# A change to a kernel

A Trainium2 kernel in raw Bass. Each change is traced through the code before it is run; then its result is given, and at the end why.

## The inputs

From the reference program:

~~~python
D_MODEL = 1024
BATCH = 1
SEQ = 1024
DEPTH = 1
DEC_BATCH = 8
DEC_SEQ = 4
PAST_LEN = 256
PAGE_SIZE = 128
HEAD_DIM = 64
W_FOX = D_MODEL // 4
W_NSA = D_MODEL // 4
W_HG = D_MODEL // 2
H_FOX = W_FOX // HEAD_DIM
H_NSA = W_NSA // HEAD_DIM
DK_HG = 128
DV_HG = 128
H_HG = W_HG // DV_HG
N_NSA_BRANCH_KV = 6
P_IN = 3 * W_FOX + H_FOX + W_NSA + N_NSA_BRANCH_KV * HEAD_DIM + 3 * H_NSA + 2 * H_HG * DK_HG + 2 * W_HG
Q_BLOCK = 128
FOX_FGATE_BIAS = 4.0
CMP_LEN = 32
CMP_STRIDE = 16
CMP_HIDDEN = 128
SLC_LEN = 64
SLC_TOPN = 16
N_LOCAL_FORCED = 2
WINDOW = 512
N_BUCKETS = 32
MAX_DIST = 128
HG_CHUNK = 64
N_EXPERTS = 16
N_GROUPS = 4
E_PER_GROUP = N_EXPERTS // N_GROUPS
TOPK = 2
D_EXPERT = 256
ALPHA = (2 * DEPTH) ** 0.25
BETA = (8 * DEPTH) ** -0.25
EPS = 1e-5
NEG = -1e30
BIG = 1e30
TINY = 1e-30
F32 = jnp.float32
kernel_name = 'hybrid_fox_nsa_hgrn2_grouped_moe_step'
~~~

The reference program's inputs, by name, type and shape:

~~~text
x_prompt: float32 [1, 1024, 1024]
x_sample: float32 [8, 4, 1024]
cache_fox_kv: float32 [1, 20, 128, 2, 4, 64]
cache_fox_logf: float32 [1, 20, 128, 4]
cache_nsa_kv: float32 [1, 20, 128, 4, 64]
state_nsa_win: float32 [1, 8, 256, 2, 64]
state_hgrn: float32 [1, 8, 4, 128, 128]
page_table: int32 [8, 2]
ln_in_g: float32 [1024]
ln_in_b: float32 [1024]
w_in: float32 [1, 1024, 3472]
b_in: float32 [1, 3472]
hg_lb_logits: float32 [1, 512]
hg_norm_g: float32 [1, 128]
nsa_cmp_w1: float32 [1, 2, 32, 64, 128]
nsa_cmp_w2: float32 [1, 2, 128, 64]
nsa_cmp_pe: float32 [1, 2, 32, 64]
rel_bias_table: float32 [32, 4]
w_out: float32 [1, 1024, 1024]
ln1_g: float32 [1, 1024]
ln1_b: float32 [1, 1024]
router_w: float32 [1024, 16]
router_bias: float32 [16]
exp_w1: float32 [1, 16, 1024, 256]
exp_w3: float32 [1, 16, 1024, 256]
exp_w2: float32 [1, 16, 256, 1024]
ln2_g: float32 [1, 1024]
ln2_b: float32 [1, 1024]
~~~

## The kernel

This version passes the check below. Parts that the changes do not touch are left out, as marked.

~~~python
import math
from contextlib import ExitStack
import numpy as np
import concourse.bass as bass
from concourse import mybir
F32 = mybir.dt.float32
I32 = mybir.dt.int32
ALU = mybir.AluOpType
ACT = mybir.ActivationFunctionType
AXX = mybir.AxisListType.X
P = 128
D = 1024
NC = D // P
# ... lines 14 to 22 left out
NE, FE = 16, 256
HR = 64
HALVES = NE + (2 * NTOK - NE) // HR
SEG = HALVES // 4
TILES = HALVES // 2
SLOTS = HALVES * HR
NLIM = -(-NTOK // HR)
assert HALVES == 4 * SEG
# ... lines 31 to 56 left out
def shape_constants():
    parts, at = [], 0
# ... lines 59 to 66 left out
    put("ident", np.eye(P))
# ... lines 68 to 95 left out
    put("limits", np.tile(np.where(np.arange(NLIM) > 0, np.arange(NLIM) * float(HR), -1.0), (P, 1)))
# ... lines 97 to 104 left out
    for n, m_ in enumerate(LEVELS):
# ... lines 106 to 121 left out
        self.sems, self.count, self.at = {}, {}, {}
# ... lines 123 to 133 left out
class Engine:
# ... lines 135 to 138 left out
    def at(self, event):
        key, n = self.ev.known[event] if self.ev.known else ("counting", 1)
        return self.ev.sem(key), n
# ... lines 142 to 144 left out
        self.last = self.key
# ... lines 146 to 148 left out
    def free(self, ring):
        n, depth = self.jobs.get(ring, -1) + 1, len(self.banks[ring])
        return self.at(("drained", ring, n - depth) if n >= depth else "ident_in")
    def emptied(self, ring):
        return self.at(("drained", ring, self.jobs[ring]))
    def bank(self, ring):
        n = self.jobs[ring] = self.jobs.get(ring, -1) + 1
        return self.banks[ring][n % len(self.banks[ring])]
# ... lines 157 to 168 left out
def program(nc, ctx, I, O_, known):
    ev = Events(nc, ctx, known)
    arena = ctx.enter_context(nc.sbuf_tensor("arena", [P, 53200], F32))
    banks = {r: [ctx.enter_context(nc.psum_tensor(f"{r}{n}", [P, 512], F32))[:, :] for n in range(4)] for r in ("vec", "act")}
    banks["turned"], banks["summed"] = banks["act"][0:3], banks["act"][3:4]
# ... lines 174 to 194 left out
    C = {n: consts[:, a:a + w] for n, (a, w) in CONST.items()}
    ident, ones = C["ident"], C["ones"]
# ... lines 197 to 211 left out
    tail = 53200 - 2 * 4096 - NC * NTOK
    z = Zone(tail)
    xT = z.take(NC * NTOK, NC)
    W = [z.take(4096, NC) for _ in range(2)]
    W_nkvg = Zone(z.at - 8192).take(NC * 400, NC)
# ... lines 217 to 229 left out
    lncol = zs.take(2 * NC, 2)
# ... lines 231 to 247 left out
    S = [[z.take(1024) for _ in range(2)] for _ in range(2)]
# ... lines 249 to 256 left out
    Wo = [Zone(attention_end + n * 4096).take(4096, NC) for n in (1, 0)]
    QN0 = Zone(attention_end).take(4 * SEQ, 4)
    assert attention_end + 4096 <= top
    zr = Zone(attention_end + NC * D)
    KC, VC, KCs, VCs, LFc = zr.take(64), zr.take(64), zr.take(120), zr.take(DB * 64, DB), zr.take(DB * NP * H, DB, NP)
    z = Zone(body + 4 * NTOK)
    X = z.take(NT * D, NT)
# ... lines 264 to 274 left out
    x1T = z.take(NC * NTOK, NC)
    Wgu = Zone(z.at - 4096).take(4 * NC * 512, 4, NC)
    z.take(3 * NC * 512)
    Wd = Zone(body - 4 * NTOK).take(4 * 2 * D, 4, 2)
    rbias, rw = zr.take(NE), zr.take(NC * 32, NC)
# ... lines 280 to 294 left out
    in_row, in_tile = zi.take(2 * NT * HR, 2 * NT), zi.take(2 * NT * HALVES, 2 * NT)
    zi.take(8 * TILES)
    rcmp = zi.take(HALVES * NE, HALVES)
    hid, hT = [zx.take(FE) for _ in range(2)], [zx.take(2 * P, 2) for _ in range(2)]
    eb = [zx.take(FE) for _ in range(2)]
    xg = [X[:, n, :].rearrange("p (c n) -> p c n", c=NC) for n in range(4)]
# ... lines 301 to 311 left out
    assert zx.at <= attention_end + NC * D
    zy = Zone(body + 4 * NTOK + NT * D)
    xgT = [zy.take(D, NC) for _ in range(2)]
# ... lines 315 to 320 left out
        return [(k, m, third) for m in ((1, 0, 2) if k < H else range(H)) for third in THIRDS]
    def pieces_during(h):
        p, n = pieces_of(h + 1), 7 if h < H - 1 else 8
        return p[:n], p[n:n + 1], p[n + 1:]
    w_view = I["w_in"][0].rearrange("(c p) n -> p c n", p=P)
    PAIRS = [(h, i, kinds) for h in range(H) for i in range(8) for kinds in (("fox", "slc"), ("win", "cmp"))]
    def unit_keys(kind, i):
        if kind == "cmp":
            return 0, min(8 * i + 7, NCMP), 1
        first = max(0, i - 4) if kind == "win" else 0
        return first * P, (i + 1 - first) * P, i + 1 - first
    def local_blocks(i):
        blocks = range(max(0, i - 4), i + 1)
        return [[b for b in blocks if b % 2 == odd] for odd in range(2)]
    def score_chunks(i, kinds):
        if kinds[0] == "win":
            even, odd = (len(b) * P for b in local_blocks(i))
            return [(0, a, n) for a, n in ((0, even), (even, odd)) if n] + [(1, 0, unit_keys("cmp", i)[1])] * (len(kinds) - 1)
        return [(j, a, min(512, unit_keys(kind, i)[1] - a)) for a in (0, 512) for j, kind in enumerate(kinds) if a < unit_keys(kind, i)[1]]
    def bias_pieces(h, i, kind, a, n):
        first, L, _ = unit_keys(kind, i)
        if kind == "fox":
            off = min(n, i * P - a)
            whole = [(0, off, cumf[h % 2][:, a:a + off])] if off > 0 else []
            return whole + ([(n - P, P, foxdiag[h % 2][:, i, :])] if a + n == L else [])
        if kind == "cmp":
            return [(0, n, skew(strip_s[h % 2], 896 - P * i + 31, [16, n]))]
        if kind == "win":
            blocks = local_blocks(i)[a > 0]
            return [(0, n, skew(strip_w[h % 2], WIN - P * i + blocks[0] * P, [2 * P, len(blocks)], [1, P]))]
        return [(0, n, strip_s[h % 2][:, 896 - P * i + a:896 - P * i + a + n])]
    def least(i, kind, j):
        return 3 + 4 * j + sum(len(bias_pieces(0, i, kind, a, n)) for k, a, n in score_chunks(i, (kind,)))
    def score_tiles(d):
# ... lines 355 to 361 stand in the diff
            ("x0_loaded", "x1_loaded", "gu0_a_loaded", "gu1_a_loaded", "gu2_a_loaded", "gu3_a_loaded", "gu0_b_loaded", "gu1_b_loaded", "gu2_b_loaded", "gu3_b_loaded", "gu_half", "d0_loaded", "d1_loaded", "d2_loaded", "d3_loaded", "xt_filled", "xt_by_act", "xt_by_vec", "gu_filled", "exp_done",
             "silu_steps", "hidden_done", "ht_filled", "ht_done", "dn_filled", "y_left", "y_right", "y0_stored", "y1_stored")}
    x1_rows = nc.dram_tensor("x1_rows", (NTOK, D), F32, kind="Internal").ap()
    y_rows = nc.dram_tensor("y_rows", (SLOTS, D), F32, kind="Internal").ap()
    block = ctx.enter_context(nc.Block())
    def bcast(src, n):
        return bass.AP(src.tensor, src.offset, [[0, P], [1, n]])
    def after(k, n):
        return not isinstance(k, int) or k >= n
    def at_position(stream, j):
        return bass.ds(j + stream * SEG, 1)
    def load_gate_up(e, stream, expert, part, **only):
        slot, one, rows_of = (stream + 1) % 4, bass.ds(expert, 1), slice(part * D // 2, (part + 1) * D // 2)
        chunks = slice(part * NC // 2, (part + 1) * NC // 2)
        for dst, src in ((Wgu[:, slot, chunks, 0:FE], I["exp_w1"]), (Wgu[:, slot, chunks, FE:], I["exp_w3"])):
            e.dma_start(dst, src[0, one, rows_of].rearrange("e (c p) f -> p (e c) f", p=P), **only).then_inc(msem[f"gu{stream}_{'ab'[part]}_loaded"], 16)
    def load_down(e, stream, expert, **only):
        slot, one = (stream + 1) % 4, bass.ds(expert, 1)
        e.dma_start(Wd[:, slot], I["exp_w2"][0, one].rearrange("e (c p) f -> p (e c) f", p=P), **only).then_inc(msem[f"d{stream}_loaded"], 16)
    @block.sync
    def _(e):
        E = Engine(ev, e, "sync")
        xp, xs = I["x_prompt"][0], I["x_sample"].rearrange("b t d -> (b t) d")
        e.dma_start(onehot[0:33, :], I["bucket_rows"]).then_inc(*E.moved("bucket_in"))
        for t in range(NT):
            e.dma_start(X1[:rows(t), t, :], xp[t * P:(t + 1) * P] if t < 8 else xs).then_inc(*E.moved(f"x{t}_in"))
            if t == 2:
                e.dma_start(ident, I["consts"][:, 0:P]).then_inc(*E.moved("ident_in"))
                for n, name in enumerate(("ln_in_g", "ln_in_b")):
                    e.dma_start(lncol[:, n, :], I[name].rearrange("(c p) -> p c", p=P), allow_slow_non_contiguous=True).then_inc(*E.moved("lncol_in"))
        b = I["b_in"][0]
        e.dma_start(bcol[:, 0:8], b[HQ:HQ + 1024].rearrange("(h p) -> p h", p=P), allow_slow_non_contiguous=True).then_inc(*E.moved("bcol_in"))
        e.dma_start(bcol[:, 8:12], b[HG:HG + 512].rearrange("(h p) -> p h", p=P), allow_slow_non_contiguous=True).then_inc(*E.moved("bcol_in"))
        e.dma_start(bcol[:, 12:13], I["hg_norm_g"][0].rearrange("(p a) -> p a", a=1), allow_slow_non_contiguous=True).then_inc(*E.moved("bcol_in"))
# ... lines 396 to 457 left out
        e.wait_ge(*E.at("VC ready"))
# ... lines 459 to 466 left out
        def load_wo(half, chunks):
            cols, name = slice(half * 512, half * 512 + 512), f"wo{half}_in"
            if chunks.start < 4:
                e.dma_start(Wo[half][0:64, chunks, :], wo_rows[0][:, chunks, cols]).then_inc(*E.moved(name))
                e.dma_start(Wo[half][64:128, chunks, :], wo_rows[1][:, chunks, cols]).then_inc(*E.moved(name))
            else:
                e.dma_start(Wo[half][:, chunks, :], wo_rows[2][:, chunks.start - 4:chunks.stop - 4, cols]).then_inc(*E.moved(name))
        load_wo(0, slice(0, 4))
        load_wo(0, slice(4, 8))
# ... lines 476 to 479 left out
        for h in range(2, H):
# ... lines 481 to 484 left out
            load_wo(1, slice(2 * h - 4, 2 * h - 2))
        for h in range(2, H):
            e.wait_ge(*E.at(("queries read", h)))
            load_wo(1, slice(2 * h, 2 * h + 2))
# ... lines 489 to 521 left out
        def next_gate_up(j, p):
            first, second = ((stream, expert_at(stream, j), fresh_at(stream, j)) for stream in (p, 2 + p))
            for part, read in enumerate(("gu_half", "gu_filled")):
# ... lines 525 to 535 left out
        with e.Fori(2, SEG) as j:
# ... lines 537 to 540 left out
        next_down(SEG - 1, 1)
# ... lines 542 to 547 left out
    def _(e):
        E = Engine(ev, e, "tensor")
        E.banks = banks
# ... lines 551 to 558 left out
        e.wait_ge(*E.at("ident_in"))
        def turn_normal(g):
            for t in GROUPS[g]:
                e.wait_ge(*E.at(("x normal", t)))
            for c in range(NC):
# ... lines 564 to 566 left out
                for n, t in enumerate(GROUPS[g]):
                    r = rows(t)
                    last = e.transpose(bk[:, n * P:n * P + r], X1[:r, t, c * P:(c + 1) * P], ident[:r, :r])
                last.then_inc(*E.filled(ring, ("x transposed pe", g)))
        def project(k, m, third):
# ... lines 572 to 575 left out
            for c in range(NC):
                last = mm(bk[:, 0:n], W[k % 2][:, c, m * P:(m + 1) * P], xT[:, c, a:a + n], start=c == 0, stop=c == NC - 1)
            last.then_inc(*E.filled("act", ("w_in used", k)))
        def project_values(h):
            for tiles in (range(0, 4), range(4, 8), range(8, 9)):
                e.wait_ge(*E.free("vec"))
                bk = E.bank("vec")
                for t in tiles:
                    r, o = rows(t), t % 4 * P
                    for c in range(NC):
                        last = mm(bk[:r, o:o + P], xT[:, c, t * P:t * P + r], W[h % 2][:, c, 3 * P:4 * P], start=c == 0, stop=c == NC - 1)
                last.then_inc(*E.filled("vec", ("w_in used", h)))
        def sample_tile(w, width, k):
# ... lines 589 to 591 left out
            for c in range(NC):
                for g in range(4):
                    last = mm(bk[NS * g:NS * g + NS, 0:n], xT[:, c, SEQ:], w[:, c, g * n:(g + 1) * n], start=c == 0, stop=c == NC - 1)
            last.then_inc(*E.filled("vec", ("w_in used", k)))
        def token_tile(t, w, width, k):
# ... lines 597 to 601 left out
            for c in range(NC):
                last = mm(bk[:r, 0:width], xT[:, c, t * P:t * P + r], w[:, c, 0:width], start=c == 0, stop=c == NC - 1)
# ... lines 604 to 606 left out
        for n, piece in enumerate(pieces_of(0)):
            if n < 3:
                e.wait_ge(*E.at(("xT ready", n)))
# ... lines 610 to 616 left out
        for h in range(H):
# ... lines 618 to 621 left out
            for l in range(8):
                for x in [("level q", h, l), ("level k", h, l)] if l < 7 else [("k", h), ("projected", h, 0)]:
                    e.wait_ge(*E.at(x))
                for g in range(2):
                    e.wait_ge(*E.free("vec"))
                    bk = E.bank("vec")
                    for c in range(4):
                        ch = slice((4 * g + c) * P, (4 * g + c + 1) * P)
# ... lines 630 to 639 left out
            for g in range(2):
                e.wait_ge(*E.free("act"))
                bk = E.bank("act")
                for c in range(4):
                    last = e.transpose(bk[:, c * P:(c + 1) * P], ke[:, (4 * g + c) * P:(4 * g + c + 1) * P], ident)
# ... lines 645 to 647 left out
            e.transpose(bk[:NS, 0:P], ke[:, SEQ:], ident).then_inc(*E.filled("act"))
            e.wait_ge(*E.at(("KeT", h)))
            e.wait_ge(*E.at(("V ready", h)))
# ... lines 651 to 689 left out
        def turn_keys(t):
# ... lines 691 to 693 left out
            for h in range(H):
                last = e.transpose(bk[0:64, h * P:(h + 1) * P], fkv[:, t, h * HD:(h + 1) * HD], ident)
            last.then_inc(*E.filled("act"))
        def turn_sparse_keys(t):
# ... lines 698 to 700 left out
            for n, a in enumerate((0, 64, 256 if t % 2 else 192)):
                last = e.transpose(bk[:, n * P:(n + 1) * P], nkvg[:, t, a:a + P], ident)
            last.then_inc(*E.filled("vec"))
        def turn_cached_keys(b):
            e.wait_ge(*E.free("act"))
            bk = E.bank("act")
            for n in range(4):
                last = e.transpose(bk[:, n * P:(n + 1) * P], KVT[:, b + n // NP, n % NP, :], ident)
# ... lines 709 to 716 left out
        for t in range(NT):
            token_tile(t, W_nkvg, 400, 6)
            if t == 0:
# ... lines 720 to 722 left out
                e.transpose(bk[:, 0:32], pe_sb[0:32, :], ident[0:32, 0:32]).then_inc(*E.filled("vec"))
# ... lines 724 to 764 left out
        def scores(d):
            h, i, kinds = PAIRS[d]
            for j, a, n in score_chunks(i, kinds):
# ... lines 768 to 770 left out
                s = slice(0, 64) if kind == "fox" or odd else slice(64, 128)
# ... lines 772 to 780 left out
        def transposes(d):
            h, i, kinds = PAIRS[d]
            e.wait_ge(*E.at(("probs", d)))
            for j, kind in enumerate(kinds):
                _, L, nb = unit_keys(kind, i)
                for a in range(0, nb, 4):
                    e.wait_ge(*E.free("turned"))
                    bk = E.bank("turned")
                    for c in range(min(4, nb - a)):
                        n = min(P, L)
                        last = e.transpose(bk[:n, c * P:(c + 1) * P], score_tiles(d)[j][:, (a + c) * P:(a + c) * P + n], ident)
                    last.then_inc(*E.filled("turned", ("probs turned", d)))
        def values(d):
# ... lines 794 to 804 left out
            else:
                bk = E.banks["summed"][0]
# ... lines 807 to 819 left out
        e.wait_ge(*E.at("LF ready"))
        decay_rows(0)
        E.stage("attn")
        e.wait_ge(*E.at("QT ready"))
# ... lines 824 to 827 left out
        for d in range(n + 3):
            if d == 1:
# ... lines 830 to 833 left out
                e.wait_ge(*E.at("KC ready"))
            if d == 2:
                e.wait_ge(*E.emptied("act"))
            if d == 4:
                e.wait_ge(*E.at("VC ready"))
# ... lines 839 to 852 left out
        def project_out(t, half, between=None):
            r = rows(t)
            if t == 0:
                e.wait_ge(*E.at(f"wo{half}_in"))
            e.wait_ge(*E.free("vec"))
            bk = E.bank("vec")
            for c in range(NC):
                src = oTh[:, c - 4, t * P:t * P + r] if c >= 4 else QT[:, c, t * P:t * P + r]
                last = mm(bk[:r], src, Wo[half][:, c, :], start=c == 0, stop=c == NC - 1)
# ... lines 862 to 864 left out
        def project_samples():
# ... lines 866 to 868 left out
            for c in range(NC):
                src = oTh[:, c - 4, SEQ:NTOK] if c >= 4 else oTs[:, c, :]
                for g in range(4):
                    last = mm(bk[32 * g:32 * g + 32, 0:256], src, Wo[g // 2][:, c, g % 2 * 256:g % 2 * 256 + 256], start=c == 0, stop=c == NC - 1)
            last.then_inc(*E.filled("vec"))
        def turn_sample_keys():
            e.wait_ge(*E.free("vec"))
            bk = E.bank("vec")
            for j, src in enumerate((fkv8[:NS, 0:P], fkv8[:NS, P:2 * P], nkvg8[:NS, 64:192], nkvg8[:NS, 256:384])):
                last = e.transpose(bk[:, j * NS:(j + 1) * NS], src, ident[:NS, :NS])
            last.then_inc(*E.filled("vec"))
            e.wait_ge(*E.at("sparse_keys_in"))
            for b in range(0, DB, 2):
                e.wait_ge(*E.free("act"))
                bk = E.bank("act")
                for n in range(4):
                    last = e.transpose(bk[:, n * P:(n + 1) * P], KK[:, b + n // NP, n % NP, :], ident)
                last.then_inc(*E.filled("act"))
        def turn_fox_keys():
            e.wait_ge(*E.at("fox_cache_in"))
            for b in range(DB):
                e.wait_ge(*E.free("act"))
                bk = E.bank("act")
                for c in range(2):
                    for j in range(NP):
                        last = e.transpose(bk[:, (2 * c + j) * P:(2 * c + j + 1) * P], FoxK[:, b, j, c * P:(c + 1) * P], ident)
# ... lines 895 to 912 left out
        def sample_scores():
# ... lines 914 to 916 left out
            group = lambda b: slice(32 * (b // 2), 32 * (b // 2) + 32)
# ... lines 918 to 927 left out
            for s, slot in ((slice(64, 128), 2), (slice(0, 64), 3)):
# ... lines 929 to 940 left out
        def turn_sample_probs():
            for k in range(4):
# ... lines 943 to 945 left out
                if k < 3:
                    e.transpose(bk[:, 0:P], Ss[k][:, 0:P], ident)
                    e.transpose(bk[:, P:2 * P], Ss[k][:, P:2 * P], ident)
                    last = e.transpose(bk[:NS, 2 * P:3 * P], Ss[k][:, 2 * P:SK], ident)
                else:
                    last = e.transpose(bk[:NCMPS, 0:P], Ss[k][:, 0:NCMPS], ident)
                last.then_inc(*E.filled("act"))
        def sample_values():
# ... lines 954 to 967 left out
            for bb in range(2):
                for j in (2, 0, 1):
                    n = NS if j == 2 else P
                    for k, new, old in ((1, slice(192, 256), slice(64, 128)), (2, slice(320, 384), slice(0, 64))):
# ... lines 972 to 979 left out
        def turn_sample_sums():
# ... lines 981 to 983 left out
            for n in range(4):
                last = e.transpose(bk[:, n * P:(n + 1) * P], fox_sums[:, n * P:(n + 1) * P], ident)
# ... lines 986 to 988 left out
            e.transpose(bk[:, 0:P], sparse_sums, ident).then_inc(*E.filled("vec"))
        def turn_x1(t):
            e.wait_ge(*E.at(("x1", t)))
            r = rows(t)
            for half in range(2):
                ring = "act" if half else "vec"
                e.wait_ge(*E.free(ring))
                bk = E.bank(ring)
                for c in range(4):
                    last = e.transpose(bk[:, c * P:c * P + r], X[:r, t, (4 * half + c) * P:(4 * half + c + 1) * P], ident[:r, :r])
                last.then_inc(*E.filled(ring, ("x1 read", t)))
        def route_logits(g):
# ... lines 1001 to 1008 left out
            for c in range(NC):
                o = slice(32 * (c % 4), 32 * (c % 4) + 32)
                last = mm(bk[o, 0:n], rw[:, c, :], x1T[:, c, a:a + n], start=c < 4, stop=c >= 4)
            last.then_inc(*E.filled("act"))
        def late_logits(tiles, bk):
            for t in tiles:
# ... lines 1015 to 1017 left out
                for c in range(NC):
                    o = slice(32 * (c % 4), 32 * (c % 4) + 32)
                    last = mm(bk[o, a:a + n], rw[:, c, :], x1T[:, c, t * P:t * P + n], start=c < 4, stop=c >= 4)
            return last
        def sum_logits(g):
# ... lines 1023 to 1025 left out
            for n, t in enumerate(ROUTED[g]):
# ... lines 1027 to 1048 left out
            if t == 5:
                for x in ROUTED[0]:
                    turn_x1(x)
            if t == 6:
                sum_logits(1)
        project_samples()
        project_out(7, 0)
        turn_x1(6)
        project_out(7, 1)
        turn_x1(8)
        ahead = E.jobs["act"] + 2
        e.wait_ge(*E.at(("drained", "act", ahead - len(banks["act"]))))
        late_logits((6, 8), banks["act"][ahead % len(banks["act"])])
        turn_x1(7)
        e.wait_ge(*E.free("act"))
        late_logits((7,), E.bank("act")).then_inc(*E.filled("act"))
        sum_logits(2)
        e.wait_ge(*E.at("choices"))
        e.wait_ge(*E.free("vec"))
        bk = E.bank("vec")
        n = NT * NE
        mm(bk[:, 0:n], C["before"], rm.rearrange("p t n -> p (t n)"), start=True, stop=False)
        mm(bk[:, 0:n], ones, csum[:, 0:NT, :].rearrange("p t n -> p (t n)"), start=False, stop=True)
        mm(bk[:, n:n + NE], ones, csum[:, NT, :], start=True, stop=True).then_inc(*E.filled("vec"))
        e.wait_ge(*E.free("vec"))
        bk = E.bank("vec")
        for x in range(2 * NT):
            e.wait_ge(*E.at(("rows placed", x // NT)))
            last = mm(bk[0:HR, 0:HALVES], in_row[:, x, :], in_tile[:, x, :], start=x == 0, stop=x == 2 * NT - 1)
        last.then_inc(*E.filled("vec"))
        e.wait_ge(*E.emptied("act"))
        e.wait_ge(*E.at("turns counted"))
        n = TILES * 8
        mm(order_bank[:, 0:n], C["before"], in_turn.rearrange("p k t -> p (k t)"), start=True, stop=False)
# ... lines 1083 to 1101 stand in the diff
            if after(k, 1):
                e.wait_ge(msem["hidden_done"], k)
            for part, read in enumerate(("gu_half", "gu_filled")):
                for g in range(2):
                    e.wait_ge(msem[f"gu{2 * g + p}_{'ab'[part]}_loaded"], 32 * j + 32)
                for c in range(part * NC // 2, (part + 1) * NC // 2):
                    for g in range(2):
                        o, slot = slice(HR * g, HR * g + HR), (2 * g + p + 1) % 4
                        last = mm(gu_bank[p][o], xgT[p][:, c, o], Wgu[:, slot, c, :], start=c == 0, stop=c == NC - 1)
                last.then_inc(msem[read], 1)
        def down(k, j, p):
            e.wait_ge(msem["ht_done"], k + 2)
            for g in range(2):
                e.wait_ge(msem[f"d{2 * g + p}_loaded"], 16 * j + 16)
            for half, done in enumerate(("y_left", "y_right")):
                e.wait_ge(msem[done], k + 1)
                for f in range(2):
                    for g in range(2):
                        o, slot = slice(HR * g, HR * g + HR), (2 * g + p + 1) % 4
                        last = mm(dn_bank[half][o], hT[p][:, f, o], Wd[:, slot, f, half * 512:(half + 1) * 512], start=f == 0, stop=f == 1)
                last.then_inc(msem["dn_filled"], 1)
        turn_rows(0, 0, 0)
        turn_rows(1, 1, 1)
        gate_up(0, 0, 0)
        e.wait_ge(*E.at("places known"))
        for t in range(8):
            last = mm(order_bank[:, 256:296], in_place[:, t, :], ordered[:, t].rearrange("p v n -> p (v n)"), start=t == 0, stop=t == 7)
        last.then_inc(*E.done("order known"))
        def two_tiles(i, odd):
            turn_rows(2 * i + 2, 0, 0 if odd else 2)
            turn_hidden(2 * i, 0)
            gate_up(2 * i + 1, i, 1)
            down(2 * i, i, 0)
            turn_rows(2 * i + 3, 1, 1 if odd else 3)
            turn_hidden(2 * i + 1, 1)
            gate_up(2 * i + 2, i + 1, 0)
            down(2 * i + 1, i, 1)
        two_tiles(0, False)
        with e.Fori(0, SEG // 2 - 1) as i:
            two_tiles(2 * i + 1, True)
            two_tiles(2 * i + 2, False)
        turn_hidden(TILES - 2, 0)
        gate_up(TILES - 1, SEG - 1, 1)
        down(TILES - 2, SEG - 1, 0)
        turn_hidden(TILES - 1, 1)
        down(TILES - 1, SEG - 1, 1)
    @block.scalar
    def _(e):
        E = Engine(ev, e, "scalar")
        E.banks = banks
        act = e.activation
        def roots(g):
            r = rstd[:, GROUPS[g][0]:GROUPS[g][-1] + 1]
            e.wait_ge(*E.at(("variances", "ln0", g)))
            act(r, r, ACT.Sqrt).then_inc(*E.done(("rstd", "ln0", g)))
        def turned(g, rings=("vec", "act")):
            a, n = GROUPS[g][0] * P, sum(rows(t) for t in GROUPS[g])
            for c in range(NC):
                if c == 6 and g < 2:
                    roots(g + 1)
                ring = "act" if c % 2 else "vec"
                if ring in rings:
                    e.wait_ge(*E.full(ring))
                    bk = E.job(ring)
                    act(xT[:, c, a:a + n], bk[:, 0:n], ACT.Identity, bias=lncol[:, 1, c:c + 1], scale=lncol[:, 0, c:c + 1]).then_inc(*E.drained(ring, ("xT ready", g)))
        def transposed(dst, tag, tiles=range(NT)):
            for t in tiles:
                r = rows(t)
                e.wait_ge(*E.full("act"))
                bk = E.job("act")
                e.copy(dst[:, 4:8, t * P:t * P + r], bk.rearrange("p (c n) -> p c n", c=4)[:, :, 0:r]).then_inc(*E.drained("act", tag))
        E.stage("ln0")
        e.wait_ge(*E.at(("eps", 0)))
        act(rstd[:, 0:1], eps_col, ACT.Sqrt).then_inc(*E.done("root table"))
        roots(0)
        for a in range(0, STRIPW, 512):
            n = min(512, STRIPW - a)
            e.wait_ge(*E.full("act"))
# ... lines 1180 to 1186 left out
        def projected(k, m, third):
# ... lines 1188 to 1199 left out
            last.then_inc(*E.drained("act", "QT ready"))
# ... lines 1201 to 1207 left out
        for n, piece in enumerate(pieces_of(0)):
# ... lines 1209 to 1214 left out
        for h in range(H):
# ... lines 1216 to 1220 left out
            if h == H - 1:
                e.wait_ge(*E.at("bcolq ready"))
# ... lines 1223 to 1238 left out
            for g in range(2):
                e.wait_ge(*E.full("act"))
                bk = E.job("act")
                e.copy(KeT[:, 4 * g:4 * g + 4, :], bk.rearrange("p (c n) -> p c n", c=4)).then_inc(*E.drained("act"))
            e.wait_ge(*E.full("act"))
            bk = E.job("act")
            e.copy(KeT[:NS, 8, :], bk[:NS, 0:P]).then_inc(*E.drained("act", ("KeT", h)))
            if h < H - 1:
                softplus(h + 1)
            for a, n in CHUNKS:
                e.wait_ge(*E.full("act"))
                bk = E.job("act")
                e.copy(oraw[:, a:a + n], bk[:, 0:n]).then_inc(*E.drained("act"))
# ... lines 1252 to 1265 left out
        for t in range(8):
            e.wait_ge(*E.full("act"))
            bk = E.job("act")
            e.copy(KT[0:64, :, t * P:(t + 1) * P], bk[0:64].rearrange("p (c n) -> p c n", c=4)).then_inc(*E.drained("act", "KT by act"))
        for b in range(0, DB, 2):
# ... lines 1271 to 1273 left out
            for kv in range(2):
                turned = bk[64 * kv:64 * kv + 64].rearrange("p (w r two) -> p two r w", r=8, two=2)
                for odd in range(2):
                    last = e.copy(tokens2[64 * odd:64 * odd + 64, kv, :, at:at + PAST // 8], turned[:, odd])
# ... lines 1278 to 1286 left out
        e.wait_ge(*E.at("QT ready"))
        for h in range(H):
            e.copy(QN0[0:64, h, :], QT[64:128, h, :]).then_inc(*E.done("queries copied"))
# ... lines 1290 to 1294 left out
        def compressed_keys():
            e.wait_ge(*E.full("act"))
            bk = E.job("act")
            e.copy(KC[64:128, 0:NCMP], bk[64:128, 0:NCMP]).then_inc(*E.done())
            e.copy(KCs[64:128, :], bk[64:128, NCMP:HALF_GELU]).then_inc(*E.drained("act", "KC ready"))
# ... lines 1300 to 1302 left out
        def sums(d):
# ... lines 1304 to 1306 left out
            e.copy(QT[:, h, i * P:(i + 1) * P], bk[:, 0:P]).then_inc(*E.done(("sums copied", d)))
        for it in range(n + 3):
# ... lines 1309 to 1314 left out
            if 0 <= d < n:
                h, i, kinds = PAIRS[d]
                for j, kind in enumerate(kinds):
                    _, L, nb = unit_keys(kind, i)
                    w = min(P, L)
                    for a in range(0, nb, 4):
# ... lines 1321 to 1325 left out
                        e.copy(turned_tiles(d)[j][:w, a:a + k, :], bk[:w, 0:k * P].rearrange("p (c n) -> p c n", c=k)).then_inc(*E.drained("turned", ("pt", d, j)))
            if it >= 4 and it % 2 == 0:
                sums(it - 3)
            if it < n:
                h, i, kinds = PAIRS[it]
                for j, kind in enumerate(kinds):
                    _, L, _ = unit_keys(kind, i)
# ... lines 1333 to 1342 left out
        def sparse_keys_turned():
            for b in range(0, DB, 2):
                e.wait_ge(*E.full("act"))
                bk = E.job("act")
                e.copy(KK[:, b:b + 2].rearrange("p b j n -> p (b j n)"), bk).then_inc(*E.drained("act", "sparse keys turned"))
        def fox_keys_turned():
            for b in range(DB):
                e.wait_ge(*E.full("act"))
                bk = E.job("act")
                e.copy(FoxK[:, b].rearrange("p j n -> p (j n)"), bk).then_inc(*E.drained("act", "fox keys turned"))
# ... lines 1353 to 1357 left out
        def sample_probs_turned():
            for k in range(4):
                e.wait_ge(*E.full("act"))
                bk = E.job("act")
                if k < 3:
                    e.copy(PTs[k][:, 0:2, 0:P], bk[:, 0:2 * P].rearrange("p (c n) -> p c n", c=2)).then_inc(*E.done())
                    e.copy(PTs[k][:NS, 2, 0:P], bk[:NS, 2 * P:3 * P]).then_inc(*E.drained("act"))
                else:
                    e.copy(PTs[k][:NCMPS, 0, 0:P], bk[:NCMPS, 0:P]).then_inc(*E.drained("act", "sample PT"))
        def logit_parts(g):
# ... lines 1368 to 1370 left out
            e.copy(parts[:, 0:n], bk[:, 0:n]).then_inc(*E.drained("act", ("logit parts", g)))
# ... lines 1372 to 1377 left out
            last = act(rs[:, t:t + full, :], bk[:, 0:full * NE].rearrange("p (t n) -> p t n", n=NE), ACT.Exp, scale=-1.0)
            if full < n:
                last.then_inc(*E.done())
                last = act(rs[:NS, 8, :], bk[:NS, full * NE:n * NE], ACT.Exp, scale=-1.0)
            last.then_inc(*E.drained("act", ("router exp", g)))
        def deviation_of(t):
            e.wait_ge(*E.at(("variance", "ln1", t)))
            act(rstd[:rows(t), t:t + 1], rstd[:rows(t), t:t + 1], ACT.Sqrt).then_inc(*E.done(("deviation", "ln1", t)))
        for t in SERVED[:-1]:
            if t == 1:
                sparse_keys_turned()
            if t == 2:
                fox_keys_turned()
                sample_exps()
            if t == 4:
                sample_probs_turned()
            if t == 5:
                transposed(x1T, ("x1T by act", 0), ROUTED[0])
            if t == 6:
                logit_parts(0)
                router_exp(0)
                transposed(x1T, ("x1T by act", 1), ROUTED[1])
                logit_parts(1)
                router_exp(1)
            rstd_of("ln1", t)
            if t == 8:
                transposed(x1T, ("x1T by act", 6), [6])
                act(spare[:, 0:1], eps_col, ACT.Sqrt).then_inc(*E.done())
        deviation_of(7)
        act(spare[:, 1:2], eps_col, ACT.Exp).then_inc(*E.done())
        transposed(x1T, ("x1T by act", 8), [8])
        transposed(x1T, ("x1T by act", 7), [7])
        logit_parts(2)
        router_exp(2)
        def rows_turned(k, b):
# ... lines 1413 to 1419 stand in the diff
                e.wait_ge(msem["hidden_done"], k)
# ... lines 1421 to 1427 stand in the diff
        gate_exp(0, 0)
        def deviation(n):
            r = P if n < 8 else NS
            e.wait_ge(*E.at(("variance", "ln2", n)))
            act(rstd[:r, n:n + 1], mv[:r, n, 1:2], ACT.Sqrt, bias=eps_out[:r]).then_inc(*E.done(("deviation", n)))
        def first_weighed(n):
            r, weight = (P, order_c[:, 0, n:n + 1]) if n < 8 else (NS, c12[:NS, 0, n:n + 1])
            e.wait_ge(*E.at(("gathered", n)))
            act(pair[n][0][:r], pair[n][0][:r], ACT.Copy, scale=weight).then_inc(*E.done(("first weighed", n)))
        def two_tiles(i):
            for b in range(2):
                k = 2 * i + 1 + b
                rows_turned(k + 1, b)
                hidden_turned(k - 1, b)
                if isinstance(k, int) and k >= FIRST + 3:
                    deviation(k - FIRST - 3)
                gate_exp(k, 1 - b)
                if isinstance(k, int) and k >= FIRST + 2:
                    first_weighed(k - FIRST - 2)
        two_tiles(0)
        with e.Fori(1, FIRST // 2 + 1) as i:
            two_tiles(i)
        for i in range(FIRST // 2 + 1, TILES // 2 - 1):
            two_tiles(i)
        hidden_turned(TILES - 2, 0)
        deviation(TILES - FIRST - 4)
        gate_exp(TILES - 1, 1)
        first_weighed(TILES - FIRST - 3)
        hidden_turned(TILES - 1, 1)
        deviation(TILES - FIRST - 3)
        for n in range(TILES - FIRST - 2, NT):
            first_weighed(n)
            deviation(n)
    @block.vector
    def _(e):
        E = Engine(ev, e, "vector")
        E.banks = banks
        tt, ts, stt, cp = e.tensor_tensor, e.tensor_scalar, e.scalar_tensor_tensor, e.tensor_copy
# ... lines 1466 to 1475 left out
        for g, tiles in enumerate(GROUPS):
            for t in tiles:
                r = rows(t)
                e.wait_ge(*E.at(f"x{t}_in"))
                for half in range(2):
                    e.bn_stats(stats[:r, t, 6 * half:6 * half + 6], X1[:r, t, 512 * half:512 * half + 512]).then_inc(*E.done())
# ... lines 1482 to 1508 left out
        for c in range(0, NC, 2):
# ... lines 1510 to 1525 left out
        ts(bcolq[:, 0, :], bcolq[:, 0, :], HD ** -0.5, None, ALU.mult).then_inc(*E.done("bcolq ready"))
# ... lines 1527 to 1529 left out
        for h in range(H):
# ... lines 1531 to 1557 left out
            for l in range(10):
# ... lines 1559 to 1568 left out
                if l == 1:
# ... lines 1570 to 1576 left out
                    tt(V[:NS, 8, :], bk[:NS, 0:P], b_v[:NS, h * P:(h + 1) * P], ALU.add).then_inc(*E.drained("vec", ("V ready", h)))
# ... lines 1578 to 1625 left out
        for t in range(NT):
# ... lines 1627 to 1629 left out
            if t == 8:
                for g in range(4):
                    s, o = slice(NS * g, NS * g + NS), slice(g * P, (g + 1) * P)
                    ins = tt(fkv8[:NS, o], bk[s, 0:P], b_fkv[s, o], ALU.add)
                    ins.then_inc(*(E.done() if g < 3 else E.drained("vec", ("fkv", t), "fkv ready")))
                continue
            tt(fkv[:, t, :], bk[:r], b_fkv[:r], ALU.add).then_inc(*E.drained("vec", ("fkv", t), "fkv ready"))
# ... lines 1637 to 1643 left out
        def sparse_keys_turned(t):
# ... lines 1645 to 1648 left out
            s = slice(0, 64) if t % 2 else slice(64, 128)
            cp(KW[s, t // 2 * P:(t // 2 + 1) * P], bk[s, 2 * P:3 * P]).then_inc(*E.drained("vec", "KT by vec"))
        for t in range(NT):
# ... lines 1652 to 1654 left out
            if t == 8:
                for g in range(4):
                    s, o = slice(NS * g, NS * g + NS), slice(g * 100, g * 100 + 100)
                    ins = tt(nkvg8[:NS, o], bk[s, 0:100], b_nkvg[s, o], ALU.add)
                    ins.then_inc(*(E.done() if g < 3 else E.drained("vec", ("nkvg", t), "nkvg ready")))
                sparse_keys_turned(t - 2)
                continue
            tt(nkvg[:, t, :], bk[:r, 0:400], b_nkvg[:r], ALU.add).then_inc(*E.drained("vec", ("nkvg", t), "nkvg ready"))
# ... lines 1663 to 1671 left out
        e.wait_ge(*E.at("nkvg ready"))
# ... lines 1673 to 1680 left out
        stt(LF, tmp9[:, :, 0:4], 0.0, LF, ALU.min, ALU.subtract).then_inc(*E.done("LF ready"))
# ... lines 1682 to 1684 left out
        for n, g in enumerate((1, 2, 0)):
# ... lines 1686 to 1712 left out
        def compressed_values():
# ... lines 1714 to 1718 left out
            cp(VCs[:NCMPS], bk[:NCMPS].rearrange("p (b d) -> p b d", b=DB)).then_inc(*E.drained("vec", "VC ready"))
# ... lines 1720 to 1732 left out
        def scores(d):
# ... lines 1734 to 1742 left out
            for j, a, n in score_chunks(i, kinds):
# ... lines 1744 to 1747 left out
                for x, (o, w, bias) in enumerate(pieces):
# ... lines 1749 to 1759 left out
        def normalise(d):
# ... lines 1761 to 1767 left out
            for j, kind in enumerate(kinds):
# ... lines 1769 to 1798 left out
        def sample_operands():
# ... lines 1800 to 1802 left out
            for h in range(H):
                s = slice(64 * (h % 2), 64 * (h % 2) + 64)
                q = QTs[:, h, :].rearrange("p (b q) -> p b q", q=DS)
                cp(skew(QSall[s, h // 2, :], 4 * h, [16, DB], [1, DS]), q[0:64]).then_inc(*E.done())
                for s in (slice(0, 64), slice(64, 128)):
# ... lines 1808 to 1867 left out
        def sample_outputs():
            e.wait_ge(*E.full("vec"))
            bk = E.job("vec")
            for h in range(H):
                s = slice(64 * (h % 2), 64 * (h % 2) + 64)
# ... lines 1873 to 1882 left out
        def add_residual(t, half):
            r = rows(t)
            x = X[:r, t, half * 512:(half + 1) * 512]
# ... lines 1886 to 1890 left out
            e.bn_stats(stats[:r, t, 6 * half:6 * half + 6], x).then_inc(*E.done())
        def add_sample_residual():
# ... lines 1893 to 1899 left out
            for half in range(2):
                e.bn_stats(stats[:NS, 8, 6 * half:6 * half + 6], X[:NS, 8, 512 * half:512 * half + 512]).then_inc(*E.done())
# ... lines 1902 to 1928 left out
        def route(tiles):
            o, n = slice(tiles[0], tiles[-1] + 1), len(tiles)
# ... lines 1931 to 2012 left out
        step(ts(cnt, cnt, float(HR), None, ALU.mult))
        tt(slot, bk[:, 0:NT * NE].rearrange("p (t n) -> p t n", n=NE), cnt.unsqueeze(1).to_broadcast(b3), ALU.add).then_inc(*E.drained("vec"))
        e.wait_ge(*E.own())
        for n, r in enumerate((r1, r2)):
# ... lines 2017 to 2021 left out
        for dst, whole, op, by in ((tile_of, tile_int, ALU.logical_shift_right, 6), (row_of, row_int, ALU.bitwise_and, HR - 1)):
            step(ts(whole, i18, by, None, op))
            step(cp(dst, whole))
        for n in range(2):
            x = slice(n * NT, (n + 1) * NT)
            for dst, width, at in ((in_tile, HALVES, tile_of), (in_row, HR, row_of)):
# ... lines 2028 to 2030 left out
                    step(tt(dst[:, x], dst[:, x], C["token_id"][:, x].unsqueeze(2).to_broadcast(w), ALU.mult))
            E.ev.at[("rows placed", n)] = (E.key, E.ev.count[E.key])
        e.wait_ge(*E.full("vec"))
        bk = E.job("vec")
        cp(row_token[0:HR], bk[0:HR, 0:TILES]).then_inc(*E.done())
        cp(row_token[HR:P], bk[0:HR, TILES:HALVES]).then_inc(*E.drained("vec", "row tokens"))
        e.wait_ge(*E.own())
        for n in ("hidden_done", "ht_done", "y_left", "y_right"):
            e.sem_inc(msem[n], 1)
        step(ts(over_turn, tile_of, float(SEG), 1.0 - 2 * SEG, ALU.is_ge, ALU.mult))
        step(stt(turn, tile_of, 2.0, over_turn, ALU.mult, ALU.add))
        for limit, less in ((2 * SEG, 2 * SEG + 1), (3 * SEG, 2 * SEG - 1)):
            step(ts(over_turn, tile_of, float(limit), -float(less), ALU.is_ge, ALU.mult))
            step(tt(turn, turn, over_turn, ALU.add))
        step(tt(last_turn, turn[:, 0:8], turn[:, NT:NT + 8], ALU.max))
        e.memset(marks, 1.0).then_inc(*E.done())
        e.wait_ge(*E.own())
        e.memset(skew(marks, 0, [8, TILES]), 0.0).then_inc(*E.done())
        step(ts(over_turn, tile_of, 2.0 * SEG, float(HR), ALU.is_ge, ALU.mult))
        step(stt(over_turn, turn, float(P), over_turn, ALU.mult, ALU.add))
        step(tt(turn_slot, over_turn, row_of, ALU.add))
        step(cp(i18, turn_slot))
        slots = turn_slot.rearrange("p (n t) -> p n t", n=2)
        w = [P, TILES, 8]
        step(tt(in_turn, C["iota"][:, 0:TILES].unsqueeze(2).to_broadcast(w), last_turn.unsqueeze(1).to_broadcast(w), ALU.is_equal))
        step(e.tensor_tensor_scan(upto.rearrange("p k t -> p (k t)"), marks, in_turn.rearrange("p k t -> p (k t)"), 0.0, ALU.mult, ALU.add))
        step(tt(before_it, upto, in_turn, ALU.subtract), "turns counted")
        tn = [P, HALVES, NE]
        step(tt(rcmp, cum.unsqueeze(1).to_broadcast(tn), C["iota"][:, 0:HALVES].unsqueeze(2).to_broadcast(tn), ALU.is_le))
        step(e.tensor_reduce(ek, rcmp, AXX, ALU.add))
        step(ts(ek, ek, NE - 1.0, None, ALU.min))
        step(cp(ek_int, ek))
        step(tt(change[:, 1:], ek[:, 1:], ek[:, 0:HALVES - 1], ALU.not_equal))
        step(cp(change_int[:, 1:], change[:, 1:]), "changes known")
        def rows_turned(k, b):
# ... lines 2066 to 2072 stand in the diff
            ts(eb[b], eb[b], 1.0, None, ALU.add).then_inc(msem["silu_steps"], 1)
            e.wait_ge(msem["silu_steps"], 3 * k + 1)
            e.reciprocal(eb[b], eb[b]).then_inc(msem["silu_steps"], 1)
            e.wait_ge(msem["silu_steps"], 3 * k + 2)
            tt(eb[b], eb[b], g, ALU.mult).then_inc(msem["silu_steps"], 1)
            e.wait_ge(msem["silu_steps"], 3 * k + 3)
            tt(hid[b], eb[b], u, ALU.mult).then_inc(msem["hidden_done"], 1)
        def output(k, b, buffer):
            rows_ = xg[buffer].rearrange("p c n -> p (c n)")
            if after(k, 2):
                e.wait_ge(msem[f"y{b}_stored"], 8 * k - 8 * b)
            for half, done in enumerate(("y_left", "y_right")):
                e.wait_ge(msem["dn_filled"], 2 * k + 1 + half)
                stt(ysb[b][:, half, :], rows_[:, half * 512:half * 512 + 512], ALPHA, dn_bank[half], ALU.mult, ALU.add).then_inc(msem[done], 1)
        def places():
            w = [P, TILES, 8]
            e.wait_ge(*E.at("turns summed"))
            step(cp(totals, order_bank[:, TILES * 8:TILES * 9]))
            step(e.tensor_tensor_scan(starts, ones[:, 0:TILES], totals, 0.0, ALU.mult, ALU.add))
            step(tt(starts, starts, totals, ALU.subtract))
            step(tt(before_it, order_bank[:, 0:TILES * 8].rearrange("p (k t) -> p k t", t=8), starts.unsqueeze(2).to_broadcast(w), ALU.add))
            step(tt(before_it, before_it, in_turn, ALU.mult))
            step(e.tensor_reduce(place, before_it.rearrange("p k t -> p t k"), AXX, ALU.add))
            step(cp(place_int, place))
            step(ts(tile8_int, place_int, 7, None, ALU.logical_shift_right))
            step(ts(row8_int, place_int, P - 1, None, ALU.bitwise_and))
            step(cp(place_tile, tile8_int))
            step(cp(place_row, row8_int))
            w = [P, 8, P]
            step(tt(in_place, C["iota"].unsqueeze(1).to_broadcast(w), place_row.unsqueeze(2).to_broadcast(w), ALU.is_equal))
            w = [P, 8, 8]
            for v, column in enumerate((C["token_id"], slots[:, 0], slots[:, 1], c12[:, 0], c12[:, 1])):
                step(tt(ordered[:, :, v, :], C["iota"][:, 0:8].unsqueeze(1).to_broadcast(w), place_tile.unsqueeze(2).to_broadcast(w), ALU.is_equal))
                step(tt(ordered[:, :, v, :], ordered[:, :, v, :], column[:, 0:8].unsqueeze(2).to_broadcast(w), ALU.mult))
            E.ev.at["places known"] = (E.key, E.ev.count[E.key])
# ... lines 2108 to 2110 left out
        def weighed_sum(n):
# ... lines 2112 to 2116 left out
            for half in range(2):
                e.bn_stats(stats[:r, n, 6 * half:6 * half + 6], b[:, 512 * half:512 * half + 512]).then_inc(*E.done())
# ... lines 2119 to 2130 left out
        for n, r in enumerate((r1, r2)):
# ... lines 2132 to 2139 left out
        e.wait_ge(*E.at("order known"))
        step(cp(order_int, order_bank[:, 256:280].rearrange("p (v n) -> p v n", v=3)))
        step(cp(order_c, order_bank[:, 280:296].rearrange("p (v n) -> p v n", v=2)), "order ready")
        def two_tiles(i, odd):
            for b in range(2):
                k = 2 * i + 1 + b
                rows_turned(k + 1, b)
                if isinstance(k, int) and k >= FIRST + 3:
                    norm(k - FIRST - 3)
                silu(k, 1 - b)
                output(k - 1, b, 2 * odd + b)
                if isinstance(k, int) and k >= FIRST + 2:
                    weighed_sum(k - FIRST - 2)
        two_tiles(0, False)
        with e.Fori(0, FIRST // 4) as i:
            two_tiles(2 * i + 1, True)
            two_tiles(2 * i + 2, False)
        for i in range(FIRST // 2 + 1, TILES // 2 - 1):
            two_tiles(i, i % 2 == 1)
# ... lines 2159 to 2168 left out
    def _(e):
        E = Engine(ev, e, "gpsimd")
# ... lines 2171 to 2196 left out
        e.wait_ge(*E.at("fkv ready"))
        e.wait_ge(*E.at("nkvg ready"))
        e.wait_ge(*E.at("LF ready"))
# ... lines 2200 to 2209 left out
        for d, (h, i, kinds) in enumerate(PAIRS):
# ... lines 2211 to 2227 left out
        def fetch(k):
            e.indirect_dma_start(xg[k % 4].rearrange("p c n -> p (c n)"), None, x1_rows,
                                 bass.IndirectOffsetOnAxis(ap=row_token[:, k % 2 * SEG + k // 2:k % 2 * SEG + k // 2 + 1], axis=0)).then_inc(msem[f"x{k % 2}_loaded"], 16)
# ... lines 2231 to 2248 left out
        for k in range(TILES):
            if k + 2 < TILES:
                e.wait_ge(msem["xt_filled"], 2 * k + 2)
# ... lines 2252 to 2254 left out
            if k == FIRST + 1:
                e.wait_ge(*E.at("order ready"))
# ... lines 2257 to 2293 left out
~~~

## The check

Each version is built for the chip and then run in the instruction-level simulator with its race detector on. The run must end, and the outputs must be finite and agree with the reference within bounds. A version can fail by a data race, a semaphore race, a deadlock, NaN or inf, wrong values, a read of memory that it has not written, or a refusal by the build. The simulator fills memory that was never written with NaN and refuses most reads of bytes that still belong to an earlier tile.

## Change 1, to the kernel above

~~~diff
--- before.py
+++ after.py
@@ -355,7 +355,8 @@
         return Sw[d // 2 % 2] if d % 2 else S[d // 2 % 2]
     def turned_tiles(d):
         return PTw if d % 2 else PT
-    xt_bank, ht_bank = (banks["act"][0], banks["vec"][0]), banks["act"][1]
+    xt_bank, ht_bank = (banks["act"][0], banks["vec"][0]), (banks["act"][1][:, 0:P], banks["act"][3][:, 3 * P:])
+    row_halves = slice(0, HR), slice(HR, P)
     gu_bank, dn_bank = (banks["vec"][1], banks["vec"][2]), (banks["act"][2], banks["vec"][3])
     order_bank = banks["act"][3]
     msem = {n: ctx.enter_context(nc.semaphore(f"moe_{n}")) for n in
@@ -1083,19 +1084,24 @@
         mm(order_bank[:, 0:n], ones, before_it.rearrange("p k t -> p (k t)"), start=False, stop=True)
         mm(order_bank[:, n:n + TILES], ones, upto[:, :, 7], start=True, stop=True).then_inc(*E.done("turns summed"))
         def turn_rows(k, b, buffer):
+            e.wait_ge(*E.at("ident_in"))
             e.wait_ge(msem[f"x{b}_loaded"], 8 * k - 8 * b + 16)
             if after(k, 1):
                 e.wait_ge(msem["xt_by_act"], k)
                 e.wait_ge(msem["xt_by_vec"], k)
-            for half in range(2):
-                for c in range(4):
-                    last = e.transpose(xt_bank[half][:, c * P:(c + 1) * P], xg[buffer][:, 4 * half + c, :], ident)
-                last.then_inc(msem["xt_filled"], 1)
+            for c in range(NC):
+                for half, r in enumerate(row_halves):
+                    last = e.transpose(xt_bank[half][:, c * HR:(c + 1) * HR], xg[buffer][r, c, :], ident[r, r])
+                    if c == NC - 1:
+                        last.then_inc(msem["xt_filled"], 1)
         def turn_hidden(k, b):
             e.wait_ge(msem["hidden_done"], k + 2)
+            e.wait_ge(*E.at("ident_in"))
             e.wait_ge(msem["ht_done"], k + 1)
-            e.transpose(ht_bank[:, 0:P], hid[b][:, 0:P], ident)
-            e.transpose(ht_bank[:, P:2 * P], hid[b][:, P:2 * P], ident).then_inc(msem["ht_filled"], 1)
+            for f in range(2):
+                for half, r in enumerate(row_halves):
+                    last = e.transpose(ht_bank[half][:, f * HR:(f + 1) * HR], hid[b][r, f * P:(f + 1) * P], ident[r, r])
+            last.then_inc(msem["ht_filled"], 1)
         def gate_up(k, j, p):
             e.wait_ge(msem["xt_by_act"], k + 1)
             e.wait_ge(msem["xt_by_vec"], k + 1)
@@ -1413,7 +1419,7 @@
             e.wait_ge(msem["xt_filled"], 2 * k + 1)
             if after(k, 2):
                 e.wait_ge(msem["gu_filled"], k - 1)
-            e.copy(xgT[b][:, 0:4, :], xt_bank[0].rearrange("p (c n) -> p c n", c=4)).then_inc(msem["xt_by_act"], 1)
+            e.copy(xgT[b][:, :, 0:HR], xt_bank[0].rearrange("p (c n) -> p c n", c=NC)).then_inc(msem["xt_by_act"], 1)
         def gate_exp(k, b):
             e.wait_ge(msem["gu_filled"], k + 1)
             if after(k, 1):
@@ -1421,7 +1427,9 @@
             act(eb[b], gu_bank[b][:, 0:FE], ACT.Exp, scale=-1.0).then_inc(msem["exp_done"], 1)
         def hidden_turned(k, b):
             e.wait_ge(msem["ht_filled"], k + 1)
-            e.copy(hT[b], ht_bank[:, 0:2 * P].rearrange("p (c n) -> p c n", c=2)).then_inc(msem["ht_done"], 1)
+            for half, r in enumerate(row_halves):
+                last = e.copy(hT[b][:, :, r], ht_bank[half].rearrange("p (c n) -> p c n", c=2))
+            last.then_inc(msem["ht_done"], 1)
         e.wait_ge(*E.at("row tokens"))
         rows_turned(0, 0)
         rows_turned(1, 1)
@@ -2066,7 +2074,7 @@
             e.wait_ge(msem["xt_filled"], 2 * k + 2)
             if after(k, 2):
                 e.wait_ge(msem["gu_filled"], k - 1)
-            cp(xgT[b][:, 4:8, :], xt_bank[1].rearrange("p (c n) -> p c n", c=4)).then_inc(msem["xt_by_vec"], 1)
+            cp(xgT[b][:, :, HR:], xt_bank[1].rearrange("p (c n) -> p c n", c=NC)).then_inc(msem["xt_by_vec"], 1)
         def silu(k, b):
             g, u = gu_bank[b][:, 0:FE], gu_bank[b][:, FE:]
             e.wait_ge(msem["exp_done"], k + 1)
~~~

### Trace

1. The diff, hunk by hunk.
- Hunk 1: `ht_bank` changes from `banks["act"][1]` to a pair, `act1[:, 0:128]` and `act3[:, 384:512]`; `act3` is also `order_bank`. `row_halves` is new: rows 0:64 and 64:128.
- Hunk 2, `turn_rows` (TensorE): adds a wait on `ident_in`; 8 transposes of 128×128 become 16 of `xg[buffer][r, c, :]` (64×128) with `ident[r, r]`; both `xt_filled` increments sit at c = 7.
- Hunk 2, `turn_hidden`: adds the same wait; 2 transposes become 4, into `ht_bank[half][:, f*64:(f+1)*64]`; one `ht_filled` increment on the last.
- Hunk 3, ScalarE `rows_turned`: copies `xt_bank[0]` into `xgT[b][:, :, 0:HR]`.
- Hunk 4, ScalarE `hidden_turned`: two copies into `hT[b][:, :, r]`, `ht_done` on the second.
- Hunk 5, VectorE `rows_turned`: copies `xt_bank[1]` into `xgT[b][:, :, HR:]`.

2. Shapes in `turn_rows`. For c = 0, half 0: input `xg[0:64, 0, :]` is [64, 128], output `act0[:, 0:64]` is [128, 64]. For c = 3, half 1: input partitions 64:128, `ident[64:128, 64:128]` is a 64×64 identity starting at partition 64 like the data, output `vec0[:, 192:256]`. For c = 7 the columns are 448:512, the end of the bank. The Trainium skill page "TensorE: Matmul & The Clock Gate" states that the row tile position comes from the start partition of both operands, at 0/32/64/96; 0 and 64 match on both operands.

3. Data layout. Bank `half` holds column c·64 + n = feature chunk c of row 64·half + n. `rearrange("p (c n) -> p c n", c=NC)` gives [128, 8, 64], matching `xgT[b][:, :, 0:64]` and `[:, :, 64:128]`. `gate_up` reads `xgT[p][:, c, o]` with o = 0:64 or 64:128, the same content as before. For the hidden tile, `ht_bank[half]` is 128 columns, viewed as [128, 2, 64], written to `hT[b][:, :, r]`; `down` reads `hT[p][:, f, o]` with the f-th 128 columns of `hid` on partitions. The values agree.

4. Do two row tiles write one bank? The Trainium skill page "PSUM — Partial Sum Buffer" says different row tiles may not access one bank at once, and that no two engines may touch one bank × quadrant together, whatever the columns. Inside `turn_rows`, half 0 goes to act0 and half 1 to vec0; inside `turn_hidden`, act1 and act3. Each of act0, vec0 and act1 now sees only one row tile in this phase. act3 also receives full-row matmuls, taken up in step 7.

5. `xt_filled` counts. Each call adds 2: at c = 7 half 0 (value 2k+1), then half 1 (2k+2). Matmuls complete in program order on TensorE, so 2k+1 covers all eight writes to act0, and 2k+2 all sixteen. ScalarE waits `2 * k + 1`, reading act0 while TensorE finishes in vec0, another bank. VectorE waits `2 * k + 2`. GpSimd's `xt_filled >= 2k+2` still means all of TensorE's reads of `xg` for tile k are done. For k = 0: 1, 2; k = 1: 3, 4. Reuse of both banks is closed by `xt_by_act >= k` and `xt_by_vec >= k`. The two copies write interleaved but disjoint byte ranges of `xgT[b]`, columns 0:64 and 64:128 of each chunk.

6. `ht_filled`, `ht_done` and the added waits. One increment each per tile, as before. `turn_hidden(k)` waits `ht_done >= k+1`: the seed 1 plus the copies of tiles 0..k−1, and that increment rides on the second ScalarE copy, behind the first in a strict FIFO queue. `ident_in` was already waited on at the start of the TensorE program, so the new waits pass at once, also inside `Fori`, and add no event.

7. act3 shared with `order_bank`. Column ranges: the first writes use `0:8*TILES` and `8*TILES:9*TILES`; the later ones 256:296; the new hidden half 384:512. `TILES` is 24 if `NTOK` = 1056 (16 + 2096 // 64 = 48 halves), giving columns 0:216; `NTOK` is among the left-out lines, but the passing layout already keeps this range below 256. Bytes are disjoint; the question is simultaneous bank access.
- TensorE order: matmuls into `order_bank` ("turns summed"), `turn_rows(0)`, `turn_rows(1)`, `gate_up(0)`, wait "places known", 8 matmuls into 256:296 ("order known"), `turn_rows(2, 0, 2)`, then `turn_hidden(0, 0)`, the first new write to act3.
- VectorE reads act3 in `places()`, closed before "places known", and then in `cp(order_int, order_bank[:, 256:280]...)` and `cp(order_c, order_bank[:, 280:296]...)` after `wait "order known"`.

8. Is `turn_hidden(0)` ordered after those two copies? Its waits are `hidden_done >= 2`, `ident_in` and `ht_done >= 1`. `hidden_done` is 1 from the seed `sem_inc`, and 2 after `silu(0, 0)`. VectorE's `two_tiles` starts at k = 1 with `silu(k, 1 - b)`, so `silu(0, 0)` stands before `two_tiles(0, False)`. Between the `wait "order known"` line and `two_tiles(0, False)` every line is printed, and no `silu` is there. So `silu(0, 0)` runs earlier, in the left-out lines before the copies, and `hidden_done >= 2` does not cover the copies.

9. Does `turn_rows(2, 0, 2)` close the gap? It waits `x0_loaded >= 32`, `xt_by_act >= 2`, `xt_by_vec >= 2`. VectorE's `two_tiles(0)` begins with `rows_turned(2, 0)`, so `rows_turned(0)` and `rows_turned(1)` also precede the copies, and `xt_by_vec >= 2` is met without them. `x0_loaded >= 32` comes from `fetch(2)`, gated by `xt_filled >= 2`; GpSimd's wait on "order ready" comes only at `k == FIRST + 1`, later. No printed wait puts VectorE's reads of act3 before TensorE's write to `act3[:, 384:448]`.

10. Timing of the overlap. After "order known", TensorE issues 16 short transposes and then writes act3 on all 128 partitions, while VectorE issues two copies with a `step` wait between them, reading act3 on all partitions. ScalarE's `hidden_turned(0, 0)` read of `act3[:, 384:512]`, gated by `ht_filled >= 1` and preceded by `rows_turned(2, 0)` with `xt_filled >= 5`, is likewise unordered with those VectorE reads. Before the change act1 carried the hidden tile and act3 had no TensorE write after "order known". From tile 1 on, `hidden_done >= 3` comes from `silu(1, 1)`, which follows the copies on VectorE, so only tile 0 is exposed.

11. Remaining places. The earlier act-ring users of act1 and act3 are closed by `E.emptied("act")` before the order matmuls. The full-row matmuls into 256:296 stand sixteen transposes before the row-tile write in program order, and the two differ in tiling mode, while the PSUM page's collision of two TensorE writes is between row tiles of one tiling mode. That accumulation group has ended before any transpose clears bank bits, and cleared bits leave data intact. No SBUF is added; every byte read from `ht_bank` is written in the same tile.

12. Weighing. Shapes, layout and counts hold, so there is no ground for wrong values, a deadlock or a refusal from the printed lines. The finding is the PSUM bank act3: TensorE's write in `turn_hidden(0, 0)` and ScalarE's following read share bank and quadrants with VectorE's `cp(order_int, ...)` and `cp(order_c, ...)`, and no semaphore chain links them. The missing order holds on every schedule, though the columns differ, so a pass remains possible if only overlapping bytes are compared. The forecast is a data race by PSUM bank conflict on act3 at the first hidden tile.

Verdict before the run: it fails with a data race (chance of passing: 32 in 100).

### Result

The version failed with a data race.

~~~text
PsumBankConflict: PSUM bank conflict (core 0): PE WRITE(act3) and the earlier DVE READ(act3) both use PSUM bank 7, partitions 0-31, and nothing orders them: the earlier instruction is DVE instruction #1554 and engine PE is only synchronized with DVE instructions through #1553.
Prior Instruction I-11261 : DVE TensorCopy wait:S[p5_by_tensor]>=73 out=[dt.int32@arena_set+47555:[[53200, 128], [1, 24]]] in=[dt.float32@act3_set+256:[[512, 128], [1, 24]]]  update:S[p5_by_vector]++1
Current Instruction I-6538 :  PE Matmult out=[dt.float32@act3_set+384:[[512, 128], [1, 64]]] in=[dt.float32@arena_set+3404864:[[53200, 64], [1, 64]], dt.float32@arena_set+3448741:[[53200, 64], [1, 128]]] start_tensor_calc=True stop_tensor_calc=True is_transpose=True tile_size=(64, 128) tile_position=(64, 0) 
~~~

## Trying a fix

Steps 8 to 10 found this: DVE #1554, I-11261, is `cp(order_int, ...)` reading 24 columns at act3+256; PE I-6538 is `turn_hidden(0, 0)` writing act3+384 at tile position (64, 0). TensorE must wait for "order ready", which also covers `cp(order_c, ...)`.

~~~diff
--- before.py
+++ after.py
@@ -1096,4 +1096,6 @@
                         last.then_inc(msem["xt_filled"], 1)
         def turn_hidden(k, b):
+            if not after(k, 1):
+                e.wait_ge(*E.at("order ready"))
             e.wait_ge(msem["hidden_done"], k + 2)
             e.wait_ge(*E.at("ident_in"))
~~~

"order ready" marks the second copy, and `step` runs it after the first, so both reads of act3 precede tile 0's transposes and ScalarE's later read. The copies need "order known", which TensorE signals before this wait, so no cycle appears in the printed lines. Only k = 0 gets the wait, outside `Fori`. The remaining risk is a second conflict, hidden so far, between the two row tiles or in left-out lines. Chance of passing: 84 in 100.

The patched version passed the check.

The run confirms that a wait on "order ready" in `turn_hidden(0, 0)` removes the conflict, and no second fault showed; the patched version was not run on a chip. It is a cure, and the whole change stays. The wait holds back that call's act1 transposes too, though only act3 needs it; `turn_rows(2, 0, 2)` may still overlap the copies. That `step` orders the two copies and marks the second as "order ready" rests on its left-out body.

## Why change 1 failed

The Trainium skill page "PSUM — Partial Sum Buffer" gives the rule: two engines may not access one bank × quadrant at once, even at disjoint columns. On trn2 such an overlap raises `PSUM_COLLISION` and mostly gives colliding readers wrong data (not run on a chip). Before the change `ht_bank` lay in act1, so TensorE had no write to act3 left after "order known".

The trace in hindsight. The forecast was right, and steps 7 to 9 decided it. One count is off by one: steps 10 and 11 put sixteen transposes between the matmuls into 256:296 and the write to act3, but there are seventeen, since `turn_hidden(0, 0)` first writes half 0 into act1. Step 8 inferred that `silu(0, 0)` stands in lines that are left out; the message bears out its conclusion that the waits stop short of the copy. The doubt in step 12, that only overlapping bytes are compared, is settled: columns 256:280 and 384:448 conflicted by bank. The second pair of step 10, ScalarE's read of `act3[:, 384:512]`, is ordered in the patched version: it waits on `ht_filled`, which for tile 0 follows the "order ready" wait.

To carry over. When a change moves a PSUM tile into spare columns of a bank already in use, list every other engine's access to that bank and, where the two share a quadrant, find the wait chain that orders it before or after each new write and read. Disjoint columns do not separate two engines within one bank × quadrant.
